# Gate matrix construction: eight-token groups shared between VectorE and GpSimd, with bf16 one-hots for the second key

A Trainium2 kernel in raw Bass, reviewed for correctness before it was run.

## The reference

~~~python
import math
import jax, jax.numpy as jnp
from jax import lax
import numpy as np
D_MODEL = 1024
BATCH = 1
SEQ = 1024
DEPTH = 1
DEC_BATCH = 8
DEC_SEQ = 4
PAST_LEN = 4096
PAGE_SIZE = 128
N_MEM = 256
EPS = 1e-6
A_HEADS = 8
A_KV_HEADS = 2
A_GROUP = A_HEADS // A_KV_HEADS
A_HD = 64
WINDOW = 128
A_BLOCK = 128
N_BUCKETS = 32
MAX_DISTANCE = 128
B_HEADS = 4
B_DK = 64
B_DV = 128
B_RANK = 16
B_TAU = 16.0
B_CHUNK = 64
C_HEADS = 4
C_HD = 128
P_HEADS = 8
P_NKEYS = 128
P_DKEY = 256
P_TOPK = 16
P_EXPERTS = P_NKEYS * P_NKEYS
P_BLOCK = 256
A_W = A_HEADS * A_HD
A_KVW = A_KV_HEADS * A_HD
B_KW = B_HEADS * B_DK
B_VW = B_HEADS * B_DV
C_W = C_HEADS * C_HD
N_BRANCH = 3
IN_SIZES = (A_W, A_KVW, A_KVW, B_KW, B_KW, B_VW, B_RANK, B_VW, C_W, N_BRANCH * D_MODEL)
IN_OFFSETS = [int(o) for o in np.cumsum(IN_SIZES)[:-1]]
IN_WIDTH = int(sum(IN_SIZES))
kernel_name = 'hybrid_swa_gla_mem_peer_step'
def rmsnorm(x, g):
    xf = x.astype(jnp.float32)
    y = xf * lax.rsqrt(jnp.mean(xf * xf, axis=-1, keepdims=True) + EPS)
    return (y * g.astype(jnp.float32)).astype(x.dtype)
def t5_bucket(dist):
    n = jnp.maximum(dist, 0)
    max_exact = N_BUCKETS // 2
    nf = jnp.maximum(n, 1).astype(jnp.float32)
    large = max_exact + (jnp.log(nf / max_exact) / math.log(MAX_DISTANCE / max_exact)
                         * (N_BUCKETS - max_exact)).astype(jnp.int32)
    large = jnp.minimum(large, N_BUCKETS - 1)
    return jnp.where(n < max_exact, n, large)
def rel_bias_heads(rel_bias, dist):
    q, s = dist.shape
    b = rel_bias.astype(jnp.float32)[t5_bucket(dist)]
    return jnp.transpose(b, (2, 0, 1)).reshape(A_KV_HEADS, A_GROUP, q, s)
def sink_probs(scores, valid, sinks):
    scores = jnp.where(valid, scores, -jnp.inf)
    m = jnp.maximum(jnp.max(scores, axis=-1), sinks)
    p = jnp.exp(scores - m[..., None])
    return p / (jnp.sum(p, axis=-1) + jnp.exp(sinks - m))[..., None]
def window_attn_prompt(q, k, v, sinks, rel_bias):
    B, T = q.shape[:2]
    nb = T // A_BLOCK
    qb = q.reshape(B, nb, A_BLOCK, A_KV_HEADS, A_GROUP, A_HD)
    kc = k.reshape(B, nb, A_BLOCK, A_KV_HEADS, A_HD)
    vc = v.reshape(B, nb, A_BLOCK, A_KV_HEADS, A_HD)
    prev = lambda t: jnp.pad(t[:, :-1], ((0, 0), (1, 0), (0, 0), (0, 0), (0, 0)))
    kb = jnp.concatenate([prev(kc), kc], axis=2)
    vb = jnp.concatenate([prev(vc), vc], axis=2)
    qi = jnp.arange(A_BLOCK)[:, None]
    kj = jnp.arange(2 * A_BLOCK)[None, :]
    dist = qi + A_BLOCK - kj
    band = (dist >= 0) & (dist < WINDOW)
    bias = rel_bias_heads(rel_bias, dist)
    in_cur = kj >= A_BLOCK
    snk = sinks.astype(jnp.float32).reshape(A_KV_HEADS, A_GROUP, 1)
    scale = A_HD ** -0.5
    def one_block(args):
        qblk, kblk, vblk, idx = args
        valid = band & ((idx > 0) | in_cur)
        s = jnp.einsum('bqkgd,bskd->bkgqs', qblk, kblk, preferred_element_type=jnp.float32) * scale + bias
        p = sink_probs(s, valid, snk)
        return jnp.einsum('bkgqs,bskd->bqkgd', p.astype(vblk.dtype), vblk)
    out = lax.map(one_block, (qb.swapaxes(0, 1), kb.swapaxes(0, 1), vb.swapaxes(0, 1), jnp.arange(nb)))
    return out.swapaxes(0, 1).reshape(B, T, A_W)
def window_attn_sample(q, k, v, k_cache, v_cache, sinks, rel_bias):
    B, T = q.shape[:2]
    wc = k_cache.shape[1]
    kk = jnp.concatenate([k_cache.astype(k.dtype), k], axis=1)
    vv = jnp.concatenate([v_cache.astype(v.dtype), v], axis=1)
    dist = (wc + jnp.arange(T))[:, None] - jnp.arange(wc + T)[None, :]
    valid = (dist >= 0) & (dist < WINDOW)
    bias = rel_bias_heads(rel_bias, dist)
    snk = sinks.astype(jnp.float32).reshape(A_KV_HEADS, A_GROUP, 1)
    qg = q.reshape(B, T, A_KV_HEADS, A_GROUP, A_HD)
    s = jnp.einsum('bqkgd,bskd->bkgqs', qg, kk, preferred_element_type=jnp.float32) * A_HD ** -0.5 + bias
    p = sink_probs(s, valid, snk)
    o = jnp.einsum('bkgqs,bskd->bqkgd', p.astype(vv.dtype), vv).reshape(B, T, A_W)
    return o, kk[:, -wc:], vv[:, -wc:]
def gla_chunk(S, inp):
    q, k, v, g = inp
    C = q.shape[1]
    b = jnp.cumsum(g, axis=1)
    o_inter = jnp.einsum('bthk,bhkv->bthv', q * jnp.exp(b), S)
    causal = jnp.tril(jnp.ones((C, C), dtype=bool))[None, :, :, None, None]
    decay = jnp.exp(jnp.where(causal, b[:, :, None] - b[:, None, :], -jnp.inf))
    attn = jnp.einsum('bthk,bshk,btshk->bhts', q, k, decay)
    o_intra = jnp.einsum('bhts,bshv->bthv', attn, v)
    b_last = b[:, -1]
    S_new = jnp.exp(b_last)[..., None] * S + jnp.einsum('bshk,bshv->bhkv', k * jnp.exp(b_last[:, None] - b), v)
    return S_new, o_inter + o_intra
def gla_branch(xq, xk, xv, xlr, xr, S0, w2, gbias, gn_g):
    B, T = xq.shape[:2]
    f32 = jnp.float32
    q = xq.reshape(B, T, B_HEADS, B_DK).astype(f32) * B_DK ** -0.5
    k = xk.reshape(B, T, B_HEADS, B_DK).astype(f32)
    v = xv.reshape(B, T, B_HEADS, B_DV).astype(f32)
    g = (jax.nn.log_sigmoid((xlr @ w2 + gbias).astype(f32)) / B_TAU).reshape(B, T, B_HEADS, B_DK)
    C = math.gcd(T, B_CHUNK)
    nc = T // C
    chunks = lambda t: t.reshape(B, nc, C, *t.shape[2:]).swapaxes(0, 1)
    S, o = lax.scan(gla_chunk, S0.astype(f32), (chunks(q), chunks(k), chunks(v), chunks(g)))
    o = o.swapaxes(0, 1).reshape(B, T, B_HEADS, B_DV)
    o = rmsnorm(o, gn_g).reshape(B, T, B_VW).astype(xr.dtype) * jax.nn.silu(xr)
    return o, S
def memory_kv(mem, norm_g, w_kv, knorm_g):
    B, N, _ = mem.shape
    mk, mv = jnp.split(rmsnorm(mem, norm_g) @ w_kv, 2, axis=-1)
    return rmsnorm(mk.reshape(B, N, C_HEADS, C_HD), knorm_g), mv.reshape(B, N, C_HEADS, C_HD)
def memory_attn(q, mk, mv):
    s = jnp.einsum('bthd,bnhd->bhtn', q, mk.astype(q.dtype), preferred_element_type=jnp.float32) * C_HD ** -0.5
    p = jax.nn.softmax(s, axis=-1)
    return jnp.einsum('bhtn,bnhd->bthd', p.astype(q.dtype), mv.astype(q.dtype))
def peer_ffn(xn, wq, k1, k2, u_tab, v_tab):
    B, T, D = xn.shape
    n = B * T
    nblk = -(-n // P_BLOCK)
    xt = jnp.pad(xn.reshape(n, D), ((0, nblk * P_BLOCK - n), (0, 0))).reshape(nblk, P_BLOCK, D)
    half = P_DKEY // 2
    k1f = k1.astype(jnp.float32)
    k2f = k2.astype(jnp.float32)
    def one_block(xb):
        q = (xb @ wq).astype(jnp.float32).reshape(P_BLOCK, P_HEADS, 2, half)
        s1 = jnp.einsum('thd,nd->thn', q[:, :, 0], k1f)
        s2 = jnp.einsum('thd,nd->thn', q[:, :, 1], k2f)
        v1, i1 = lax.top_k(s1, P_TOPK)
        v2, i2 = lax.top_k(s2, P_TOPK)
        cand = (v1[..., :, None] + v2[..., None, :]).reshape(P_BLOCK, P_HEADS, P_TOPK * P_TOPK)
        cidx = (i1[..., :, None] * P_NKEYS + i2[..., None, :]).reshape(P_BLOCK, P_HEADS, P_TOPK * P_TOPK)
        sc, sel = lax.top_k(cand, P_TOPK)
        eidx = jnp.take_along_axis(cidx, sel, axis=-1)
        gate = jax.nn.softmax(sc, axis=-1)
        hid = jnp.einsum('thkd,td->thk', u_tab[eidx], xb, preferred_element_type=jnp.float32)
        act = (jax.nn.gelu(hid, approximate=False) * gate).astype(xb.dtype)
        return jnp.einsum('thk,thkd->td', act, v_tab[eidx])
    out = lax.map(one_block, xt).reshape(nblk * P_BLOCK, D)[:n]
    return out.reshape(B, T, D)
def decoder_layer(x, p, rel_bias, mem_k, mem_v, win_k, win_v, gla_state):
    B, T, _ = x.shape
    xn = rmsnorm(x, p['norm1_g'])
    aq, ak, av, bq, bk, bv, blr, br, cq, gl = jnp.split(xn @ p['w_in'], IN_OFFSETS, axis=-1)
    aq = rmsnorm(aq.reshape(B, T, A_HEADS, A_HD), p['a_qnorm_g'])
    ak = rmsnorm(ak.reshape(B, T, A_KV_HEADS, A_HD), p['a_knorm_g'])
    av = av.reshape(B, T, A_KV_HEADS, A_HD)
    if win_k is None:
        oa = window_attn_prompt(aq, ak, av, p['a_sinks'], rel_bias)
        new_wk, new_wv = ak[:, -WINDOW:], av[:, -WINDOW:]
        gla_state = jnp.zeros((B, B_HEADS, B_DK, B_DV), jnp.float32)
    else:
        oa, new_wk, new_wv = window_attn_sample(aq, ak, av, win_k, win_v, p['a_sinks'], rel_bias)
    ob, new_S = gla_branch(bq, bk, bv, blr, br, gla_state, p['b_gate_w2'], p['b_gate_b'], p['b_gn_g'])
    cq = rmsnorm(cq.reshape(B, T, C_HEADS, C_HD), p['c_qnorm_g'])
    oc = memory_attn(cq, mem_k, mem_v).reshape(B, T, C_W)
    ga, gb, gc = jnp.split(jax.nn.sigmoid((gl + p['b_gates']).astype(jnp.float32)).astype(x.dtype), N_BRANCH, axis=-1)
    merged = ga * (oa @ p['w_br_a']) + gb * (ob @ p['w_br_b']) + gc * (oc @ p['w_br_c'])
    h = x + merged @ p['w_out']
    y = h + peer_ffn(rmsnorm(h, p['norm2_g']), p['peer_wq'], p['peer_k1'], p['peer_k2'], p['peer_u'], p['peer_v'])
    return y, new_wk, new_wv, new_S.astype(x.dtype)
def setup_inputs(seed: int = 0) -> dict:
    key = jax.random.key(seed)
    keys = jax.random.split(key, 40)
    ctr = [0]
    def nrm(shape, scale):
        k = keys[ctr[0]]
        ctr[0] += 1
        return jax.random.normal(k, shape, jnp.float32) * scale
    def gain(shape):
        return 1.0 + nrm(shape, 0.02)
    wc = min(WINDOW, PAST_LEN)
    L = DEPTH
    D = D_MODEL
    return {
        'x_prompt': nrm((BATCH, SEQ, D), 1.0),
        'x_sample': nrm((DEC_BATCH, DEC_SEQ, D), 1.0),
        'mem_prompt': nrm((BATCH, N_MEM, D), 1.0),
        'cache_win_k': nrm((L, DEC_BATCH, wc, A_KV_HEADS, A_HD), 1.0),
        'cache_win_v': nrm((L, DEC_BATCH, wc, A_KV_HEADS, A_HD), 1.0),
        'state_gla': nrm((L, DEC_BATCH, B_HEADS, B_DK, B_DV), 0.5),
        'cache_mem_k': nrm((L, DEC_BATCH, N_MEM, C_HEADS, C_HD), 1.0),
        'cache_mem_v': nrm((L, DEC_BATCH, N_MEM, C_HEADS, C_HD), 1.0),
        'norm1_g': gain((L, D)),
        'w_in': nrm((L, D, IN_WIDTH), D ** -0.5),
        'b_gates': nrm((L, N_BRANCH * D), 0.01),
        'a_qnorm_g': gain((L, A_HD)),
        'a_knorm_g': gain((L, A_HD)),
        'a_sinks': nrm((L, A_HEADS), 0.5),
        'rel_bias': nrm((N_BUCKETS, A_HEADS), 0.1),
        'b_gate_w2': nrm((L, B_RANK, B_KW), B_RANK ** -0.5),
        'b_gate_b': nrm((L, B_KW), 0.1),
        'b_gn_g': gain((L, B_DV)),
        'c_qnorm_g': gain((L, C_HD)),
        'c_knorm_g': gain((L, C_HD)),
        'mem_norm_g': gain((L, D)),
        'w_mem_kv': nrm((L, D, 2 * C_W), D ** -0.5),
        'w_br_a': nrm((L, A_W, D), A_W ** -0.5),
        'w_br_b': nrm((L, B_VW, D), B_VW ** -0.5),
        'w_br_c': nrm((L, C_W, D), C_W ** -0.5),
        'w_out': nrm((L, D, D), D ** -0.5),
        'norm2_g': gain((L, D)),
        'peer_wq': nrm((L, D, P_HEADS * P_DKEY), D ** -0.5),
        'peer_k1': nrm((L, P_NKEYS, P_DKEY // 2), (P_DKEY // 2) ** -0.5),
        'peer_k2': nrm((L, P_NKEYS, P_DKEY // 2), (P_DKEY // 2) ** -0.5),
        'peer_u': nrm((L, P_EXPERTS, D), D ** -0.5),
        'peer_v': nrm((L, P_EXPERTS, D), 0.5),
    }
def reference(x_prompt, x_sample, mem_prompt, cache_win_k, cache_win_v, state_gla, cache_mem_k, cache_mem_v,
              norm1_g, w_in, b_gates, a_qnorm_g, a_knorm_g, a_sinks, rel_bias, b_gate_w2, b_gate_b, b_gn_g,
              c_qnorm_g, c_knorm_g, mem_norm_g, w_mem_kv, w_br_a, w_br_b, w_br_c, w_out, norm2_g,
              peer_wq, peer_k1, peer_k2, peer_u, peer_v):
    y_p, y_s = x_prompt, x_sample
    wk_p, wv_p, s_p, mk_p, mv_p, wk_s, wv_s, s_s = [], [], [], [], [], [], [], []
    for l in range(DEPTH):
        p = dict(norm1_g=norm1_g[l], w_in=w_in[l], b_gates=b_gates[l], a_qnorm_g=a_qnorm_g[l],
                 a_knorm_g=a_knorm_g[l], a_sinks=a_sinks[l], b_gate_w2=b_gate_w2[l], b_gate_b=b_gate_b[l],
                 b_gn_g=b_gn_g[l], c_qnorm_g=c_qnorm_g[l], w_br_a=w_br_a[l], w_br_b=w_br_b[l],
                 w_br_c=w_br_c[l], w_out=w_out[l], norm2_g=norm2_g[l], peer_wq=peer_wq[l],
                 peer_k1=peer_k1[l], peer_k2=peer_k2[l], peer_u=peer_u[l], peer_v=peer_v[l])
        mk, mv = memory_kv(mem_prompt, mem_norm_g[l], w_mem_kv[l], c_knorm_g[l])
        y_p, nk, nv, ns = decoder_layer(y_p, p, rel_bias, mk, mv, None, None, None)
        wk_p.append(nk); wv_p.append(nv); s_p.append(ns); mk_p.append(mk); mv_p.append(mv)
        y_s, nk, nv, ns = decoder_layer(y_s, p, rel_bias, cache_mem_k[l], cache_mem_v[l],
                                        cache_win_k[l], cache_win_v[l], state_gla[l])
        wk_s.append(nk); wv_s.append(nv); s_s.append(ns)
    new_win_k_prompt = jnp.stack(wk_p)
    new_win_v_prompt = jnp.stack(wv_p)
    new_gla_prompt = jnp.stack(s_p)
    new_mem_k_prompt = jnp.stack(mk_p)
    new_mem_v_prompt = jnp.stack(mv_p)
    new_win_k_sample = jnp.stack(wk_s)
    new_win_v_sample = jnp.stack(wv_s)
    new_gla_sample = jnp.stack(s_s)
    return (y_p, y_s, new_win_k_prompt, new_win_v_prompt, new_gla_prompt, new_mem_k_prompt, new_mem_v_prompt,
            new_win_k_sample, new_win_v_sample, new_gla_sample)
_drawn_inputs = setup_inputs
def setup_inputs(seed=0):
    import zlib
    import numpy as np
    out = dict(_drawn_inputs(seed))
    spreads = {}
    factors = {'b_gates': 4.919,
     'a_qnorm_g': 3.951,
     'a_knorm_g': 9.142,
     'a_sinks': 64.0,
     'b_gn_g': 2.815,
     'c_qnorm_g': 7.132,
     'c_knorm_g': 2.914,
     'mem_norm_g': 2.931,
     'rel_bias': 7.777}
    for name, (base, spread) in spreads.items():
        noise = np.random.default_rng([zlib.crc32(name.encode()), seed]).standard_normal(out[name].shape)
        drawn = base * np.exp(spread * noise) if base else spread * noise
        out[name] = __import__('jax').numpy.asarray(drawn.astype(out[name].dtype))
    for name, factor in factors.items():
        out[name] = (out[name] * factor).astype(out[name].dtype)
    return out
~~~

## The kernel before

This version passed the check below.

Parts that the change does not touch are left out, as marked.

~~~python
from contextlib import ExitStack
import concourse.bass as bass
from concourse import mybir
F32 = mybir.dt.float32
F32R = mybir.dt.float32r
U32 = mybir.dt.uint32
ALU = mybir.AluOpType
ACT = mybir.ActivationFunctionType
AX = mybir.AxisListType.X
P = 128
D = 1024
KT = D // P
TP, NB, TS = 1024, 8, 4
T = TP + NB * TS
NMEM = 256
TM = T + NMEM
CH = T // 3
CHUNKS = [(c * CH, (c + 1) * CH) for c in range(3)]
BLK = TP // P
EPS = 1e-6
NEG = -1e30
QA, KA, QB, KB, RB, QC, NF = 0, 4, 5, 7, 9, 13, 17
WIN = 128
WK = WIN + TS
EXT = 384
GC = 64
HEADS, TOPK, NK = 8, 16, 128
NT = BLK + 1
TBG = 48
C_ID, C_BLK, C_IOTA, C_TRI, C_TRIS, C_OWN, C_SEL, C_HOT, C_END = 0, 128, 256, 384, 448, 480, 488, 496, 624
class Chain:
    def __init__(self, eng, sem, count=0):
        self.eng, self.sem, self.n = eng, sem, count
    def __call__(self, ins):
        ins.then_inc(self.sem, 1)
        self.n += 1
        self.eng.wait_ge(self.sem, self.n)
class Mem:
    pass
def tile_rows(t):
    return P if t < BLK else T - TP
def exact_product(pe, out, w, x, first, last):
    pe.matmul(out, w[0], x[0], start=first, stop=False)
    pe.matmul(out, w[0], x[1], start=False, stop=False)
    return pe.matmul(out, w[1], x[0], start=False, stop=last)
def load_small(nc, m, d, sem):
    loaded = sem("small_loaded")
    with nc.Block() as block:
        @block.sync
        def _(sp):
            n = 0
            def load(dst, src):
                nonlocal n
                sp.dma_start(dst, src).then_inc(loaded, 16)
                n += 16
            load(m.const[:], d["const"])
            load(m.norm1[:], d["norm1_g"])
            load(m.norm2[:], d["norm2_g"])
            load(m.memg[:], d["mem_norm_g"])
            for half in range(2):
                load(m.qg[64 * half:64 * half + 64, :], d["a_qnorm_g"])
                load(m.kg[64 * half:64 * half + 64, :], d["a_knorm_g"])
            load(m.cqg[:], d["c_qnorm_g"])
            load(m.ckg[:], d["c_knorm_g"])
            load(m.gng[:], d["b_gn_g"])
            load(m.gbias[:], d["b_gate_b"])
            load(m.gates_b[:], d["b_gates"])
            load(m.sink[:], d["a_sinks"].broadcast_to([P, 8]))
            for kv in range(2):
                src = bass.AP(tensor=d["a_sinks"].tensor, offset=4 * kv, ap=[[1, 4], [0, 32], [1, 1]])
                load(m.sink_s[:, kv:kv + 1], src)
# ... lines 72 to 79 left out
def bias_by_distance(nc, m, d, sem):
    with ExitStack() as ctx:
        ext = ctx.enter_context(nc.sbuf_tensor("ext", [8, EXT], F32))
        cleared, picked, ready, out, back = (sem(f"bias_{x}") for x in ("cleared", "picked", "ready", "out", "back"))
        with nc.Block() as block:
            @block.tensor
            def _(pe):
                pe.matmul(m.ps[0:8, 0, 0:WIN], m.relb[:], m.const[0:32, C_HOT:C_HOT + WIN],
                          start=True, stop=True).then_inc(picked, 1)
            @block.vector
            def _(dve):
# ... lines 91 to 95 left out
            def _(sp):
                sp.wait_ge(ready, 1)
                sp.dma_start(d["skew"], ext[:].unsqueeze(1).broadcast_to([8, P, EXT])).then_inc(out, 16)
                sp.wait_ge(out, 16)
                for h in range(8):
# ... lines 101 to 107 left out
def norm_features(nc, m, sem, tag, src, dst, parts, loads):
    width = src.shape[2]
    spans = [(a, min(a + CH, width)) for a in range(0, width, CH)]
    with ExitStack() as ctx:
        sq = ctx.enter_context(nc.sbuf_tensor(f"{tag}_sq", [P, 2, width], F32))
        root = ctx.enter_context(nc.sbuf_tensor(f"{tag}_root", [P, width], F32))
# ... lines 114 to 148 left out
def norm_and_split(nc, m, sem):
    spans = [(a, min(a + CH, T)) for a in range(0, T, CH)]
    with ExitStack() as ctx:
        sq = ctx.enter_context(nc.sbuf_tensor("n2_sq", [P, 2, T], F32))
        full = ctx.enter_context(nc.sbuf_tensor("n2_full", [P, 2, T], F32))
        root = ctx.enter_context(nc.sbuf_tensor("n2_root", [P, T], F32))
        squared, summed, rooted, inv, scaled, high, low = (
            sem(f"n2_{x}") for x in ("squared", "summed", "rooted", "inverted", "scaled", "high", "low"))
        with nc.Block() as block:
            @block.scalar
            def _(act):
# ... lines 160 to 167 left out
                for k in range(KT):
                    act.wait_ge(scaled, k + 1)
                    act.copy(m.hn[0][:, k, :], full[:, k % 2, :]).then_inc(high, 1)
            @block.tensor
            def _(pe):
# ... lines 173 to 194 left out
def project_memory(nc, m, d, sem):
    with ExitStack() as ctx:
        wk = ctx.enter_context(nc.sbuf_tensor("wmk", [P, 4, KT, P], F32))
        wv = ctx.enter_context(nc.sbuf_tensor("wmv", [P, KT, 512], F32))
        k_loaded, v_loaded, done, kept = (sem(f"mkv_{x}") for x in ("k_loaded", "v_loaded", "done", "kept"))
        with nc.Block() as block:
# ... lines 201 to 219 left out
            def _(act):
# ... lines 221 to 223 left out
                for c in range(2):
                    act.wait_ge(done, 5 + c)
                    act.copy(m.mv[:, c, :], m.ps[:, 4 + c, :]).then_inc(kept, 1)
                act.wait_ge(kept, 2)
                act.dma_start(d["out_mv"].rearrange("(c n) e -> n c e", c=2), m.mv[:]).then_inc(m.stored, 16)
def project(nc, m, d, sem):
    with ExitStack() as ctx:
        w = ctx.enter_context(nc.sbuf_tensor("w_ring", [P, 2, KT, P], F32))
        wv = ctx.enter_context(nc.sbuf_tensor("wv", [P, KT, 640], F32))
        wlr = ctx.enter_context(nc.sbuf_tensor("wlr", [P, KT, 16], F32))
        w_loaded = [sem("w_loaded0"), sem("w_loaded1")]
        done, kept, wv_loaded, wlr_loaded = (sem(f"proj_{x}") for x in ("done", "kept", "wv_loaded", "wlr_loaded"))
        with nc.Block() as block:
# ... lines 237 to 247 left out
            def _(pe):
                unit = 0
                def product(rows, width, lhs, rhs):
                    nonlocal unit
                    if unit >= 8:
                        pe.wait_ge(kept, unit - 7)
                    for k in range(KT):
                        mm = pe.matmul(m.ps[0:rows, unit % 8, 0:width], lhs(k), rhs(k), start=(k == 0),
# ... lines 256 to 271 left out
            def _(act):
                unit = 0
                def keep(dst, rows, width):
                    nonlocal unit
                    act.wait_ge(done, unit + 1)
                    act.copy(dst, m.ps[0:rows, unit % 8, 0:width]).then_inc(kept, 1)
                    unit += 1
                for n in range(NF):
# ... lines 280 to 283 left out
                for t in range(NT):
                    r = tile_rows(t)
                    keep(m.av[0:r, t, :], r, P)
                    keep(m.bv[0:r, t, :], r, 512)
                act.wait_ge(kept, unit)
                act.dma_start(d["out_wv"], m.av[:, BLK - 1, :]).then_inc(m.stored, 16)
                for b in range(NB):
# ... lines 291 to 303 left out
def norm_units(nc, m, sem, tag, units):
    with ExitStack() as ctx:
        sq = ctx.enter_context(nc.sbuf_tensor(f"{tag}_sq", [P, 4, CH], F32))
        rt = ctx.enter_context(nc.sbuf_tensor(f"{tag}_rt", [P, 4, CH], F32))
        squared, summed, rooted, inverted, scaled = (
            sem(f"{tag}_{x}") for x in ("squared", "summed", "rooted", "inverted", "scaled"))
        with nc.Block() as block:
# ... lines 311 to 327 left out
            def _(pe):
                for u, (x, ones, _, _) in enumerate(units):
                    w = x.shape[1]
                    pe.wait_ge(squared, u + 1)
                    if u >= 8:
                        pe.wait_ge(rooted, u - 7)
                    pe.matmul(m.ps[:, u % 8, 0:w], ones, sq[:, u % 4, 0:w], start=True, stop=True).then_inc(summed, 1)
            @block.vector
            def _(dve):
# ... lines 337 to 343 left out
def attend_prompt(nc, m, sem, windowed):
# ... lines 345 to 348 left out
    with ExitStack() as ctx:
        s = ctx.enter_context(nc.sbuf_tensor(f"{tag}_s", [P, 2, 4, 256], F32))
        pt = ctx.enter_context(nc.sbuf_tensor(f"{tag}_pt", [P, 2, 8, P], F32))
        st = ctx.enter_context(nc.sbuf_tensor(f"{tag}_stats", [P, 2, 6, 4], F32))
# ... lines 353 to 355 left out
        MAXI, NMAX, SUM, SINK, INV = range(5)
        def lo(n):
            return P if windowed and n == 0 else 0
        with nc.Block() as block:
            @block.tensor
            def _(pe):
                for u in range(len(units) + 1):
                    if u < len(units):
                        n, kv = units[u]
                        if u >= 2:
                            pe.wait_ge(based if windowed else expd, u - 1)
                        for j in range(4):
                            out = m.ps[:, 2 * (u % 2) + j // 2, (j % 2) * 256 + lo(n):(j % 2) * 256 + 256]
# ... lines 369 to 376 left out
                    if u >= 1:
# ... lines 378 to 382 left out
                        for j in range(4):
                            for c in range(lo(n) // P, 2):
                                i = 2 * j + c
                                mm = pe.transpose(m.ps[:, 4 + i // 4, (i % 4) * P:(i % 4) * P + P],
                                                  s[:, v % 2, j, c * P:c * P + P], ident)
                        mm.then_inc(turned, 1)
                        pe.wait_ge(pt_kept, v + 1)
                        if v >= 2:
                            pe.wait_ge(kept, v - 1)
                        for j in range(4):
                            cs = range(lo(n) // P, 2)
# ... lines 394 to 403 left out
            def _(dve):
                chain = Chain(dve, chained)
                for u in range(len(units) + 1):
                    if u < len(units):
# ... lines 408 to 412 left out
                        if u >= 2:
                            dve.wait_ge(turned, u - 1)
                        if windowed:
                            dve.scalar_tensor_tensor(x, raw, scale, m.bias[:, kv, :, a:256], ALU.mult,
# ... lines 417 to 423 left out
                        else:
                            chain(dve.tensor_reduce(z[:, MAXI, :], raw, AX, ALU.max))
                            dve.tensor_scalar(z[:, NMAX, :], z[:, MAXI, :], -scale, None, ALU.mult).then_inc(maxed, 1)
                    if u >= 1:
                        v = u - 1
# ... lines 429 to 437 left out
            def _(act):
                for u in range(len(units) + 1):
# ... lines 440 to 452 left out
                    if u >= 1:
                        v = u - 1
                        n, kv = units[v]
                        act.wait_ge(turned, v + 1)
                        if v >= 2:
                            act.wait_ge(summed, v - 1)
# ... lines 459 to 467 left out
                        act.copy(m.f[rows, q0:q0 + 4, n * P:n * P + P],
                                 m.ps[rows, 6 + v % 2, :].rearrange("p (j q) -> p j q", j=4)).then_inc(kept, 1)
def attend_memory_samples(nc, m, d, sem):
    scale = P ** -0.5
    with ExitStack() as ctx:
        kc = ctx.enter_context(nc.sbuf_tensor("sm_k", [P, 2, NB * NMEM], F32))
        vc = ctx.enter_context(nc.sbuf_tensor("sm_v", [P, NB, 512], F32))
        s = ctx.enter_context(nc.sbuf_tensor("sm_s", [P, NB, NMEM], F32))
        pt = kc[:, 0, :].rearrange("p (b r) -> p b r", r=P)
        st = ctx.enter_context(nc.sbuf_tensor("sm_stats", [P, 4], F32))
# ... lines 478 to 481 left out
        with nc.Block() as block:
# ... lines 483 to 496 left out
            def _(pe):
# ... lines 498 to 505 left out
                for i in range(16):
                    mm = pe.transpose(m.ps[:, 4 + i // 4, (i % 4) * P:(i % 4) * P + P], x[:, i * P:i * P + P],
                                      m.const[:, C_ID:C_ID + P])
                mm.then_inc(turned, 1)
                pe.wait_ge(pt_kept, 1)
                for q in range(2):
# ... lines 512 to 520 left out
            def _(dve):
# ... lines 522 to 529 left out
                chain(dve.tensor_reduce(st[:, 0:1], s[:].rearrange("p b k -> p (b k)"), AX, ALU.max))
                dve.tensor_scalar(st[:, 1:2], st[:, 0:1], -scale, None, ALU.mult).then_inc(maxed, 1)
                dve.wait_ge(expd, 1)
                chain(dve.reciprocal(st[:, 3:4], st[:, 2:3]))
                dve.tensor_scalar(s[:], s[:], st[:, 3:4], None, ALU.mult).then_inc(normed, 1)
            @block.scalar
            def _(act):
                act.wait_ge(maxed, 1)
                act.activation(s[:], s[:], ACT.Exp, bias=st[:, 1:2], scale=scale, accum_out=st[:, 2:3]).then_inc(expd, 1)
                act.wait_ge(turned, 1)
                act.copy(pt, m.ps[:, 4:8, :].rearrange("p b (i r) -> p (b i) r", i=4)).then_inc(pt_kept, 1)
                act.wait_ge(summed, 2)
                act.copy(m.f[:, QC:QC + 4, TP:T], m.ps[:, 0, 0:P].rearrange("p (h r) -> p h r", h=4))
def attend_window_samples(nc, m, d, sem):
    scale = 64 ** -0.5
    with ExitStack() as ctx:
        kk = ctx.enter_context(nc.sbuf_tensor("sw_k", [P, NB, WK], F32))
        cv = ctx.enter_context(nc.sbuf_tensor("sw_v", [P, NB, P], F32))
        q = ctx.enter_context(nc.sbuf_tensor("sw_q", [P, 4, 32], F32))
        s = ctx.enter_context(nc.sbuf_tensor("sw_s", [P, 2, NB, WK], F32))
        new = ctx.enter_context(nc.sbuf_tensor("sw_new", [P, 2, 32], F32))
        pt = ctx.enter_context(nc.sbuf_tensor("sw_pt", [P, 2, NB + 1, P], F32))
        st = ctx.enter_context(nc.sbuf_tensor("sw_stats", [P, 2, 6], F32))
# ... lines 553 to 555 left out
        with nc.Block() as block:
# ... lines 557 to 590 left out
            def _(pe):
# ... lines 592 to 600 left out
                for kv in range(2):
# ... lines 602 to 605 left out
                    for b in range(NB):
                        pe.transpose(m.ps[:, 4 * kv + b // 4, (b % 4) * P:(b % 4) * P + P], s[:, kv, b, 0:WIN], ident)
                    pe.transpose(m.ps[0:32, 4 * kv + 2, 0:P], new[:, kv, :], ident).then_inc(turned, 1)
                    pe.wait_ge(pt_kept, kv + 1)
                    for b in range(NB):
                        pe.matmul(m.ps[rows, 4 * kv + 3, 0:P], cv[:, b, rows], pt[:, kv, b, :], start=(b == 0), stop=False)
                    pe.matmul(m.ps[rows, 4 * kv + 3, 0:P], m.av[0:32, BLK, rows], pt[0:32, kv, NB, :], start=False,
                              stop=True).then_inc(summed, 1)
            @block.scalar
            def _(act):
# ... lines 616 to 619 left out
                for kv in range(2):
                    rows = slice(64 * kv, 64 * kv + 64)
                    act.wait_ge(turned, kv + 1)
                    act.copy(pt[:, kv, 0:NB, :],
                             m.ps[:, 4 * kv:4 * kv + 2, :].rearrange("p b (i r) -> p (b i) r", i=4))
# ... lines 625 to 627 left out
def prepare_gla(nc, m, g, d, sem):
    zed, done, chained, a_done, b_done, x_done = (sem(f"gla_{x}") for x in ("zed", "done", "chained", "abs", "exp", "ln"))
    tmp_done = sem("gla_tmp")
    with ExitStack() as ctx:
        z = ctx.enter_context(nc.sbuf_tensor("gla_z", [P, 2, T], F32))
        l = ctx.enter_context(nc.sbuf_tensor("gla_l", [P, 2, T], F32))
        scan = ctx.enter_context(nc.sbuf_tensor("gla_scan", [P, T], F32))
        scan_loaded = sem("gla_scan_loaded")
        with nc.Block() as block:
            @block.sync
            def _(sp):
                sp.dma_start(scan[:], d["scan"].broadcast_to([P, T])).then_inc(scan_loaded, 16)
            @block.tensor
            def _(pe):
                for j in range(2):
                    for c, (a, e) in enumerate(CHUNKS):
                        pe.matmul(m.ps[:, 3 * j + c, 0:CH], m.w2[:, j * P:j * P + P], m.lr[:, a:e],
                                  start=True, stop=True).then_inc(zed, 1)
            @block.scalar
            def _(act):
# ... lines 648 to 714 left out
def turn_keys(nc, m, g, sem):
    turned, kept = sem("turn_turned"), sem("turn_kept")
    with nc.Block() as block:
        @block.tensor
        def _(pe):
            for t in range(NT):
                r = tile_rows(t)
                if t >= 8:
                    pe.wait_ge(kept, t - 7)
                for j in range(2):
                    mm = pe.transpose(m.ps[0:r, t % 8, j * P:j * P + P], g.kl[:, j, t * P:t * P + r],
                                      m.const[:, C_ID:C_ID + P])
                mm.then_inc(turned, 1)
        @block.scalar
        def _(act):
            for t in range(NT):
                r = tile_rows(t)
                act.wait_ge(turned, t + 1)
                act.copy(g.kt[0:r, t, :], m.ps[0:r, t % 8, 0:256]).then_inc(kept, 1)
def gla_prompt(nc, m, g, d, sem):
    with ExitStack() as ctx:
        state = ctx.enter_context(nc.sbuf_tensor("gla_state", [P, 3, 2, P], F32))
        at = ctx.enter_context(nc.sbuf_tensor("gla_at", [P, 2, 2, GC], F32))
# ... lines 738 to 740 left out
        with nc.Block() as block:
            @block.tensor
            def _(pe):
# ... lines 744 to 769 left out
                for n in range(BLK):
# ... lines 771 to 774 left out
                    if n >= 1:
                        pe.wait_ge(copied, n)
                    for half in range(2):
                        rows = slice(64 * half, 64 * half + 64)
# ... lines 779 to 784 left out
                    if n >= 1:
                        pe.wait_ge(kept, n)
                    for half in range(2):
                        c = 2 * n + half
# ... lines 789 to 797 left out
            def _(dve):
# ... lines 799 to 809 left out
                for n in range(BLK):
                    for half in range(2):
# ... lines 812 to 820 left out
                        ins.then_inc(advanced, 1)
                    dve.wait_ge(copied, n + 1)
                    for e, dst in enumerate((g.aq, g.kl)):
                        x = dst[:, :, n * P:n * P + P]
                        ins = dve.tensor_tensor(x, x, m.ps[:, 4 + e, 0:256].rearrange("p (j t) -> p j t", j=2), ALU.add)
                    ins.then_inc(kept, 1)
                    if n + 1 < BLK:
                        mask(n + 1)
            @block.scalar
            def _(act):
                for n in range(BLK):
                    act.wait_ge(inner, n + 1)
                    act.wait_ge(outer, 2 * n + 2)
                    for half in range(2):
                        for e, dst in enumerate((g.aq, g.kl)):
                            a = n * P + half * GC
                            ins = act.copy(dst[:, :, a:a + GC],
                                           m.ps[:, 2 + half, e * P:e * P + P].rearrange("p (j t) -> p j t", j=2))
                    ins.then_inc(copied, 1)
            @block.sync
            def _(sp):
# ... lines 842 to 844 left out
def gla_samples(nc, m, g, d, sem):
    with ExitStack() as ctx:
        s0 = ctx.enter_context(nc.sbuf_tensor("glas_s0", [P, 2, NB, P], F32))
        vm = ctx.enter_context(nc.sbuf_tensor("glas_vm", [32, NB, 512], F32))
        at = ctx.enter_context(nc.sbuf_tensor("glas_at", [32, 2, 2, 32], F32))
# ... lines 850 to 853 left out
        with nc.Block() as block:
# ... lines 855 to 901 left out
            def _(dve):
# ... lines 903 to 908 left out
                dve.tensor_tensor(vm[:], m.bv[0:32, BLK, :].unsqueeze(1).broadcast_to([32, NB, 512]), own,
                                  ALU.mult).then_inc(split, 1)
                dve.wait_ge(copied, 1)
                dve.wait_ge(outer, 1)
                for e, dst in enumerate((g.aq, g.kl)):
# ... lines 914 to 925 left out
            def _(act):
                act.wait_ge(inner, 1)
                act.wait_ge(outer, 1)
                for e, dst in enumerate((g.aq, g.kl)):
                    ins = act.copy(dst[:, :, cols], m.ps[:, 2, e * 64:e * 64 + 64].rearrange("p (j t) -> p j t", j=2))
                ins.then_inc(copied, 1)
def finish_gla(nc, m, g, d, sem):
    units = [((g.aq, g.kl)[h % 2][:, h // 2, a:z], m.ones[:], P, m.gng) for h in range(4) for a, z in CHUNKS]
    norm_units(nc, m, sem, "glan", units)
    sig, gated = sem("silu_sigmoid"), sem("silu_gated")
    with ExitStack() as ctx:
        x = ctx.enter_context(nc.sbuf_tensor("silu_x", [P, 2, T], F32))
# ... lines 938 to 953 left out
def merge(nc, m, d, sem):
    first = (QA, RB, QC)
    with ExitStack() as ctx:
        w = ctx.enter_context(nc.sbuf_tensor("wm_ring", [P, 2, 36, P], F32))
        sg = ctx.enter_context(nc.sbuf_tensor("merge_sg", [P, 4, CH], F32))
# ... lines 959 to 1007 left out
def project_out(nc, m, d, sem):
    with ExitStack() as ctx:
        w = ctx.enter_context(nc.sbuf_tensor("wo_ring", [P, 2, KT, P], F32))
# ... lines 1011 to 1042 left out
def choose_experts(nc, m, d, sem):
    NEGK = -3e38
    with ExitStack() as ctx:
        def sb(name, shape, dt=F32):
            return ctx.enter_context(nc.sbuf_tensor(name, shape, dt))
# ... lines 1048 to 1066 left out
        with nc.Block() as block:
# ... lines 1068 to 1113 left out
            @block.gpsimd
            def _(pool):
                for n in range(2 * HEADS):
                    pool.wait_ge(w_high, n + 1)
                    pool.tensor_tensor(w[1][:, n % 2], raw[:], w[0][:, n % 2].bitcast(F32), ALU.subtract).then_inc(w_low, 1)
            @block.scalar
            def _(act):
                def round_weights(n):
                    if n < 2 * HEADS:
                        act.wait_ge(w_loaded, 16 * (n + 1))
                        if n >= 2:
                            act.wait_ge(projected, n - 1)
                        act.copy(w[0][:, n % 2], raw[:]).then_inc(w_high, 1)
                def keep_scores(n):
                    if n >= 2:
                        act.wait_ge(sc_used, n - 1)
                    for g in range(3):
# ... lines 1131 to 1133 left out
                        act.copy(sc[0:r, n % 2, 4 * g:4 * g + k, :],
                                 m.ps[0:r, 6 + u % 2, 0:k * NK].rearrange("p (t k) -> p t k", k=NK)).then_inc(sc_kept, 1)
                def keep_queries(n):
                    act.wait_ge(projected, n + 1)
# ... lines 1138 to 1154 left out
            def _(dve):
# ... lines 1156 to 1181 left out
                for h in range(HEADS):
                    for s in range(2):
                        dve.wait_ge(sc_kept, 3 * (2 * h + s + 1))
                        best16(lambda t: sc[0:tile_rows(t), s, t, :],
                               lambda t, i: top[0:tile_rows(t), s, t, 8 * i:8 * i + 8],
                               lambda t, i: idx[0:tile_rows(t), s, t, 8 * i:8 * i + 8], tiles)
                        after(0)
                        dve.tensor_copy(idf[:, s], idx[:, s]).then_inc(sc_used, 1)
                    for t in tiles:
                        r = tile_rows(t)
                        step(dve.tensor_tensor(cand[0:r, t], top[0:r, 0, t, :].unsqueeze(2).broadcast_to([r, TOPK, TOPK]),
                                               top[0:r, 1, t, :].unsqueeze(1).broadcast_to([r, TOPK, TOPK]), ALU.add))
                    after(0)
                    if h >= 1:
                        dve.wait_ge(expd, h)
                        gate_sums(h - 1, dve, step, after)
                    best16(lambda t: cand[0:tile_rows(t), t].rearrange("p a b -> p (a b)"),
                           lambda t, i: best[0:tile_rows(t), t, 8 * i:8 * i + 8],
                           lambda t, i: pos[0:tile_rows(t), t, 8 * i:8 * i + 8], tiles)
                    after(0)
                    dve.tensor_tensor(expo[:], best[:], best[:, :, 0:1].broadcast_to([P, NT, TOPK]), ALU.subtract).then_inc(centred, 1)
                    step(dve.tensor_scalar(half[:, 0], pos[:], 4, None, ALU.logical_shift_right))
                    step(dve.tensor_scalar(half[:, 1], pos[:], 15, None, ALU.bitwise_and))
                    after(0)
                    step(dve.tensor_copy(halff[:], half[:]))
                    after(0)
                    iota = m.const[:, C_IOTA:C_IOTA + TOPK].unsqueeze(1).unsqueeze(1).broadcast_to([P, NT, TOPK, TOPK])
                    for s, dst in enumerate((m.e1, m.e2)):
                        step(dve.tensor_tensor(cand[:], halff[:, s].unsqueeze(3).broadcast_to([P, NT, TOPK, TOPK]), iota,
                                               ALU.is_equal))
                        after(0)
                        step(dve.tensor_tensor(cand[:], cand[:],
                                               idf[:, s].unsqueeze(2).broadcast_to([P, NT, TOPK, TOPK]), ALU.mult))
                        after(0)
                        step(dve.tensor_reduce(dst[:, :, h * TOPK:h * TOPK + TOPK], cand[:], AX, ALU.add))
                        after(0)
                dve.wait_ge(expd, HEADS)
                gate_sums(HEADS - 1, dve, step, after)
def build_gate_matrix(nc, m, d, sem):
    with ExitStack() as ctx:
        def sb(name, shape, dt=F32):
            return ctx.enter_context(nc.sbuf_tensor(name, shape, dt))
        turned_in = sb("gm_in", [P, 3, T])
        RING = 8
        hot = sb("gm_hot", [P, RING, P])
        wgt = sb("gm_wgt", [P, RING, P])
        out = sb("gm_out", [P, 2, NK, TBG])
        turned, t_kept, made, used, copied = (sem(f"gm_{x}") for x in ("turned", "kept", "made", "used", "copied"))
        stored = [sem("gm_stored0"), sem("gm_stored1")]
        srcs = (m.e1, m.e2, m.gate)
        iota = m.const[:, C_IOTA:C_IOTA + NK]
        with nc.Block() as block:
            @block.tensor
            def _(pe):
                for s in range(3):
                    for t in range(NT):
                        r, u = tile_rows(t), s * NT + t
                        if u >= 8:
                            pe.wait_ge(t_kept, u - 7)
                        pe.transpose(m.ps[:, u % 8, 0:r], srcs[s][0:r, t, :],
                                     m.const[0:r, C_ID:C_ID + r]).then_inc(turned, 1)
            @block.scalar
            def _(act):
                for s in range(3):
                    for t in range(NT):
                        r, u = tile_rows(t), s * NT + t
                        act.wait_ge(turned, u + 1)
                        act.copy(turned_in[:, s, t * P:t * P + r], m.ps[:, u % 8, 0:r]).then_inc(t_kept, 1)
        GROUPS = TBG // 4
        with nc.Block() as block:
            @block.vector
            def _(dve):
                def group(g, first, q):
                    if not first:
                        dve.wait_ge(used, g - 1)
                    for i in range(4):
                        t = 4 * g + i
                        col = bass.ds(t, 1) if not isinstance(t, int) else slice(t, t + 1)
                        dve.tensor_scalar(hot[:, 4 * q + i, :], iota, turned_in[:, 0, col], None, ALU.is_equal)
                        ins = dve.tensor_scalar(wgt[:, 4 * q + i, :], iota, turned_in[:, 1, col], turned_in[:, 2, col],
                                                ALU.is_equal, ALU.mult)
                    ins.then_inc(made, 1)
                group(0, True, 0)
                group(1, True, 1)
                with dve.Fori(1, T // 8) as i:
                    group(2 * i, False, 0)
                    group(2 * i + 1, False, 1)
            @block.tensor
            def _(pe):
                def group(g, first, q):
                    pe.wait_ge(made, g + 1)
                    if not first:
                        pe.wait_ge(copied, g - 1)
                    for i in range(4):
                        mm = pe.matmul(m.ps[:, q, i * P:i * P + P], hot[:, 4 * q + i, :], wgt[:, 4 * q + i, :],
                                       start=True, stop=True)
                    mm.then_inc(used, 1)
                group(0, True, 0)
                group(1, True, 1)
                with pe.Fori(1, T // 8) as i:
                    group(2 * i, False, 0)
                    group(2 * i + 1, False, 1)
            @block.scalar
            def _(act):
                for blk in range(T // TBG):
                    if blk >= 2:
                        act.wait_ge(stored[blk % 2], 16 * (blk // 2))
                    with act.Fori(0, GROUPS // 2) as i:
                        for q in range(2):
                            g = 2 * i + q
                            act.wait_ge(used, g + (blk * GROUPS + 1))
                            act.copy(out[:, blk % 2, :, bass.ds(4 * g, 4)].rearrange("p n t -> p t n"),
                                     m.ps[:, q, :].rearrange("p (t n) -> p t n", t=4)).then_inc(copied, 1)
            @block.sync
            def _(sp):
                for blk in range(T // TBG):
                    sp.wait_ge(copied, GROUPS * (blk + 1))
                    sp.dma_start(d["gates"][blk], out[:, blk % 2]).then_inc(stored[blk % 2], 16)
                for i in range(2):
                    sp.wait_ge(stored[i], 16 * (T // TBG // 2))
def run_experts(nc, m, d, sem):
    GR = 2
    LAST = NK // GR - 1
    with ExitStack() as ctx:
        def sb(name, shape, dt=F32):
            return ctx.enter_context(nc.sbuf_tensor(name, shape, dt))
        u_raw = sb("x_u", [P, KT, P])
        u = (sb("x_u_high", [P, GR, KT, P], F32R), sb("x_u_low", [P, GR, KT, P], F32R))
        v_raw = [m.xn[:, 4 * i:4 * i + 4, T:TM] for i in range(GR)]
        v = (sb("x_v_high", [P, GR, D], F32R), sb("x_v_low", [P, GR, D], F32R))
        gates = sb("x_g", [P, T // TBG, GR, TBG])
        act = sb("x_act", [P, GR, T])
        split = (sb("x_act_high", [P, 2, GR, T], F32R), sb("x_act_low", [P, 2, GR, T], F32R))
        u_loaded, g_loaded = sem("x_u_loaded"), sem("x_g_loaded")
        v_loaded = [sem(f"x_v_loaded{i}") for i in range(GR)]
        hidden, gelu_done, gated, act_high, act_low, u_high, u_low, v_high, v_low, multiplied, added = (
            sem(f"x_{x}") for x in ("hidden", "gelu", "gated", "act_high", "act_low", "u_high", "u_low", "v_high",
                                    "v_low", "multiplied", "added"))
        def all_groups(eng, group):
            group(0, 0, True, False, False)
            group(1, 1, False, True, False)
            with eng.Fori(1, LAST // 2) as i:
                group(2 * i, 0, False, False, False)
                group(2 * i + 1, 1, False, False, False)
            group(LAST - 1, 0, False, False, False)
            group(LAST, 1, False, False, True)
        with nc.Block() as block:
            @block.sync
            def _(sp):
                def load_v(n, i, early):
                    if not early:
                        sp.wait_ge(v_low, n - 1)
                    sp.dma_start(v_raw[i], d["v"][bass.ds(n, 1)].rearrange("o p (k e) -> p (o k) e", k=4)).then_inc(v_loaded[i], 16)
                def group(g, p, first, second, last):
                    for i in range(GR):
                        n = g * GR + i
                        if not (first and i == 0):
                            sp.wait_ge(u_low, n)
                        sp.dma_start(u_raw[:], d["u"][bass.ds(n, 1)].rearrange("o p k n -> p (o k) n")).then_inc(u_loaded, 16)
                        if i == 0:
                            if not first:
# ... lines 1343 to 1385 left out
            def _(sc):
                def round_u(n, i, first=False):
                    sc.wait_ge(u_loaded, 16 * (n + 1))
                    if not first:
                        sc.wait_ge(hidden, 3 * (n - 1))
                    sc.copy(u[0][:, i], u_raw[:]).then_inc(u_high, 1)
                def round_act(g, p, i, early):
                    sc.wait_ge(gated, GR * g + i + 1)
                    if not early:
                        sc.wait_ge(multiplied, 24 * (g - 1))
                    sc.copy(split[0][:, p, i], act[:, i]).then_inc(act_high, 1)
                def round_v(g, i, first):
                    sc.wait_ge(v_loaded[i], 16 * (g + 1))
                    if not first:
                        sc.wait_ge(multiplied, 24 * g)
                    sc.copy(v[0][:, i].rearrange("p (k e) -> p k e", k=4), v_raw[i]).then_inc(v_high, 1)
                def gelu(n, i, first):
                    if not first:
                        sc.wait_ge(act_low, n - 1)
                    for c, (a, z) in enumerate(CHUNKS):
                        sc.wait_ge(hidden, 3 * n + c + 1)
                        sc.activation(act[:, i, a:z], m.ps[:, 3 * i + c, 0:CH], ACT.Gelu).then_inc(gelu_done, 1)
                def group(g, p, first, second, last):
                    n = GR * g
                    round_u(n + 1, 1, first)
# ... lines 1411 to 1425 left out
            @block.gpsimd
            def _(pool):
                def group(g):
                    pool.wait_ge(g_loaded, 16 * (g + 1))
                    for i in range(GR):
                        pool.wait_ge(gelu_done, 3 * (g * GR + i) + 3)
                        x = act[:, i].rearrange("p (b t) -> p b t", t=TBG)
                        pool.tensor_tensor(x, x, gates[:, :, i], ALU.mult).then_inc(gated, 1)
                with pool.Fori(0, NK // GR) as g:
                    group(g)
            @block.vector
            def _(dve):
# ... lines 1438 to 1449 left out
                def add_outputs(g):
                    for x in range(24):
# ... lines 1452 to 1454 left out
                        dve.tensor_tensor(m.x2[:, j, a:z], m.x2[:, j, a:z], m.ps[:, 6 + x % 2, 0:CH], ALU.add).then_inc(added, 1)
                def group(g, p, first, second, last):
                    n = GR * g
                    rest_u(n + 1, 1)
# ... lines 1459 to 1481 left out
def build(nc, d, until=99):
    with ExitStack() as ctx:
        m = Mem()
        signals, handles = ExitStack(), []
        def sem(name):
            handles.append(signals.enter_context(nc.semaphore(name)))
# ... lines 1488 to 1496 left out
        def sb(stack, name, shape, dt=F32):
            return stack.enter_context(nc.sbuf_tensor(name, shape, dt))
        m.ps = ctx.enter_context(nc.psum_tensor("ps", [P, 8, 512], F32))
# ... lines 1500 to 1504 left out
        m.stored = ctx.enter_context(nc.semaphore("stored"))
# ... lines 1506 to 1633 left out
OUTS = {
# ... lines 1635 to 1637 left out
SCRATCH = {"skew": (8, P, EXT), "gates": (T // TBG, NK, NK, TBG)}
def declare(nc, arrays):
    t = {name: nc.dram_tensor(f"in_{name}", x.shape, F32, kind="ExternalInput").ap() for name, x in arrays.items()}
    t.update({name: nc.dram_tensor(name, shape, F32, kind="ExternalOutput").ap() for name, shape in OUTS.items()})
    t.update({name: nc.dram_tensor(name, shape, F32).ap() for name, shape in SCRATCH.items()})
# ... lines 1643 to 1666 left out
~~~

## The change

The gate matrix was built four tokens at a time by small per-token `tensor_scalar` calls on VectorE. The new version compares a whole group of eight tokens in one broadcast `tensor_tensor` per key. The second key's one-hot is laid out in bf16 with tokens innermost, so that VectorE can run it in a packed mode. GpSimd multiplies that one-hot by the gate, TensorE fills four PSUM banks in rotation, and ScalarE evacuates one bank per four tokens.

~~~diff
--- before.py
+++ after.py
@@ -2,8 +2,9 @@
 import concourse.bass as bass
 from concourse import mybir
 F32 = mybir.dt.float32
 F32R = mybir.dt.float32r
+BF16 = mybir.dt.bfloat16
 U32 = mybir.dt.uint32
 ALU = mybir.AluOpType
 ACT = mybir.ActivationFunctionType
 AX = mybir.AxisListType.X
@@ -25,8 +26,9 @@
 EXT = 384
 GC = 64
 HEADS, TOPK, NK = 8, 16, 128
 NT = BLK + 1
+G8 = 8
 TBG = 48
 C_ID, C_BLK, C_IOTA, C_TRI, C_TRIS, C_OWN, C_SEL, C_HOT, C_END = 0, 128, 256, 384, 448, 480, 488, 496, 624
 class Chain:
     def __init__(self, eng, sem, count=0):
@@ -1220,14 +1222,16 @@
 def build_gate_matrix(nc, m, d, sem):
     with ExitStack() as ctx:
         def sb(name, shape, dt=F32):
             return ctx.enter_context(nc.sbuf_tensor(name, shape, dt))
-        turned_in = sb("gm_in", [P, 3, T])
-        RING = 8
-        hot = sb("gm_hot", [P, RING, P])
-        wgt = sb("gm_wgt", [P, RING, P])
+        key1, key2, gate = sb("gm_key1", [P, T]), sb("gm_key2", [P, T], BF16), sb("gm_gate", [P, T])
+        turned_in = (key1, key2, gate)
+        iota2 = sb("gm_iota", [P, NK, G8], BF16)
+        hot1, wgt = sb("gm_hot1", [P, 2, G8, NK]), sb("gm_wgt", [P, 2, G8, NK])
+        hot2 = sb("gm_hot2", [P, 2, NK, G8], BF16)
         out = sb("gm_out", [P, 2, NK, TBG])
-        turned, t_kept, made, used, copied = (sem(f"gm_{x}") for x in ("turned", "kept", "made", "used", "copied"))
+        turned, t_kept, hot1_made, hot2_made, weighted, used, copied = (
+            sem(f"gm_{x}") for x in ("turned", "kept", "hot1_made", "hot2_made", "weighted", "used", "copied"))
         stored = [sem("gm_stored0"), sem("gm_stored1")]
         srcs = (m.e1, m.e2, m.gate)
         iota = m.const[:, C_IOTA:C_IOTA + NK]
         with nc.Block() as block:
@@ -1245,58 +1249,73 @@
                 for s in range(3):
                     for t in range(NT):
                         r, u = tile_rows(t), s * NT + t
                         act.wait_ge(turned, u + 1)
-                        act.copy(turned_in[:, s, t * P:t * P + r], m.ps[:, u % 8, 0:r]).then_inc(t_kept, 1)
-        GROUPS = TBG // 4
-        with nc.Block() as block:
-            @block.vector
-            def _(dve):
-                def group(g, first, q):
-                    if not first:
-                        dve.wait_ge(used, g - 1)
-                    for i in range(4):
-                        t = 4 * g + i
-                        col = bass.ds(t, 1) if not isinstance(t, int) else slice(t, t + 1)
-                        dve.tensor_scalar(hot[:, 4 * q + i, :], iota, turned_in[:, 0, col], None, ALU.is_equal)
-                        ins = dve.tensor_scalar(wgt[:, 4 * q + i, :], iota, turned_in[:, 1, col], turned_in[:, 2, col],
-                                                ALU.is_equal, ALU.mult)
-                    ins.then_inc(made, 1)
+                        act.copy(turned_in[s][:, t * P:t * P + r], m.ps[:, u % 8, 0:r]).then_inc(t_kept, 1)
+            @block.vector
+            def _(dve):
+                dve.tensor_copy(iota2[:], iota.unsqueeze(2).broadcast_to([P, NK, G8]))
+        GROUPS = TBG // G8
+        with nc.Block() as block:
+            def all_groups(eng, group):
                 group(0, True, 0)
                 group(1, True, 1)
-                with dve.Fori(1, T // 8) as i:
+                with eng.Fori(1, T // G8 // 2) as i:
                     group(2 * i, False, 0)
                     group(2 * i + 1, False, 1)
-            @block.tensor
-            def _(pe):
+            @block.vector
+            def _(dve):
                 def group(g, first, q):
-                    pe.wait_ge(made, g + 1)
+                    cols = bass.ds(G8 * g, G8)
                     if not first:
-                        pe.wait_ge(copied, g - 1)
-                    for i in range(4):
-                        mm = pe.matmul(m.ps[:, q, i * P:i * P + P], hot[:, 4 * q + i, :], wgt[:, 4 * q + i, :],
-                                       start=True, stop=True)
-                    mm.then_inc(used, 1)
-                group(0, True, 0)
-                group(1, True, 1)
-                with pe.Fori(1, T // 8) as i:
-                    group(2 * i, False, 0)
-                    group(2 * i + 1, False, 1)
+                        dve.wait_ge(weighted, g - 1)
+                    dve.tensor_tensor(hot2[:, q], iota2[:], key2[:, cols].unsqueeze(1).broadcast_to([P, NK, G8]),
+                                      ALU.is_equal).then_inc(hot2_made, 1)
+                    if not first:
+                        dve.wait_ge(used, 2 * (g - 1))
+                    dve.tensor_tensor(hot1[:, q], iota.unsqueeze(1).broadcast_to([P, G8, NK]),
+                                      key1[:, cols].unsqueeze(2).broadcast_to([P, G8, NK]),
+                                      ALU.is_equal).then_inc(hot1_made, 1)
+                all_groups(dve, group)
+            @block.gpsimd
+            def _(pool):
+                def group(g, first, q):
+                    cols = bass.ds(G8 * g, G8)
+                    pool.wait_ge(hot2_made, g + 1)
+                    if not first:
+                        pool.wait_ge(used, 2 * (g - 1))
+                    pool.tensor_tensor(wgt[:, q], hot2[:, q].rearrange("p n t -> p t n"),
+                                       gate[:, cols].unsqueeze(2).broadcast_to([P, G8, NK]),
+                                       ALU.mult).then_inc(weighted, 1)
+                all_groups(pool, group)
+            @block.tensor
+            def _(pe):
+                def group(g, first, q):
+                    pe.wait_ge(hot1_made, g + 1)
+                    pe.wait_ge(weighted, g + 1)
+                    for b in range(2):
+                        if not first:
+                            pe.wait_ge(copied, 2 * (g - 2) + b + 1)
+                        for i in range(4):
+                            mm = pe.matmul(m.ps[:, 2 * q + b, i * P:i * P + P], hot1[:, q, 4 * b + i, :],
+                                           wgt[:, q, 4 * b + i, :], start=True, stop=True)
+                        mm.then_inc(used, 1)
+                all_groups(pe, group)
             @block.scalar
             def _(act):
                 for blk in range(T // TBG):
                     if blk >= 2:
                         act.wait_ge(stored[blk % 2], 16 * (blk // 2))
                     with act.Fori(0, GROUPS // 2) as i:
-                        for q in range(2):
-                            g = 2 * i + q
-                            act.wait_ge(used, g + (blk * GROUPS + 1))
-                            act.copy(out[:, blk % 2, :, bass.ds(4 * g, 4)].rearrange("p n t -> p t n"),
-                                     m.ps[:, q, :].rearrange("p (t n) -> p t n", t=4)).then_inc(copied, 1)
+                        for bank in range(4):
+                            u = 4 * i + bank
+                            act.wait_ge(used, u + (2 * blk * GROUPS + 1))
+                            act.copy(out[:, blk % 2, :, bass.ds(4 * u, 4)].rearrange("p n t -> p t n"),
+                                     m.ps[:, bank, :].rearrange("p (t n) -> p t n", t=4)).then_inc(copied, 1)
             @block.sync
             def _(sp):
                 for blk in range(T // TBG):
-                    sp.wait_ge(copied, GROUPS * (blk + 1))
+                    sp.wait_ge(copied, 2 * GROUPS * (blk + 1))
                     sp.dma_start(d["gates"][blk], out[:, blk % 2]).then_inc(stored[blk % 2], 16)
                 for i in range(2):
                     sp.wait_ge(stored[i], 16 * (T // TBG // 2))
 def run_experts(nc, m, d, sem):
~~~

## The check

The check is the build for the chip, then a run in the instruction-level simulator with its race detector on. The run must end, and the outputs must be finite and agree with the reference within bounds. The ways it can end:

A. it passes
B. a data race: two accesses to the same memory (SBUF, PSUM or DRAM) that nothing orders, a PSUM bank conflict among them
C. a semaphore race: a wait that different increments can meet, or an increment or clear that is not ordered with a wait and can change what the wait sees
D. deadlock or hang: instructions wait on each other for ever, whether the build finds the cycle, the simulator stops, or the run times out
E. NaN or inf turns up in an output or on the way
F. wrong values: finite, but they differ from the reference by more than the check allows
G. a read of memory that was never written or still holds another tile's data, or an access out of bounds
H. the build refuses the kernel: no space, an operand or instruction that the hardware rules do not allow, or a check of the builder such as low-precision accumulation
I. the chip stops the program with an error

## The review, before the run

Trip counts. T = 1056, so there are 132 groups of eight. `all_groups` runs groups 0 and 1, then `Fori(1, 66)` gives groups 2 to 131. The last column slice is 8·131 to 1056, which is in bounds. TensorE raises `used` twice per group, 264 in all. ScalarE does 22 blocks × 3 trips × 4 banks = 264 copies.

`hot2[:, q]`: VectorE writes it and GpSimd reads it after `pool.wait_ge(hot2_made, g + 1)`. Before reuse, `dve.wait_ge(weighted, g - 1)` means groups 0 to g-2 have been multiplied. That is exactly the previous user of the slot.

`hot1[:, q]`: VectorE writes it and TensorE reads it after `hot1_made >= g + 1`. Reuse waits on `used >= 2 * (g - 1)`, which both halves of group g-2 satisfy.

`wgt[:, q]`: GpSimd writes it and TensorE reads it after `weighted >= g + 1`. Reuse has the same `used` bound. Safe.

PSUM: unit U = 2g + b goes to bank 2q + b = U % 4. TensorE waits for `copied >= 2 * (g - 2) + b + 1`, the copy of unit U - 4 from the same bank. ScalarE waits for `used >= u + 12·blk + 1`. Since 12·blk is a multiple of 4, its local `bank` is the global one. The increment sits on the fourth matmul, so no bank is read while it is being written.

`start=True` on four column ranges of one bank clears written-bits only. Nothing accumulates afterwards, as before.

`out`: `ds(4 * u, 4)` with u from 0 to 11 covers all 48 columns. SP waits for 12 copies per block. `stored[blk % 2] >= 16 * (blk // 2)` is exactly the number of earlier stores from that half. Safe.

Deadlock: VectorE's group g needs GpSimd and TensorE only at g-2. GpSimd needs the current one-hot and TensorE at g-2. TensorE needs the current operands and ScalarE at g-2. There is no cycle. Each new semaphore has one producer, so no foreign increment can satisfy a wait.

First block: `iota2` is written by a `tensor_copy` with no increment, and the block's end is all that orders it before the loop. The old code relied on the same for its last eight `turned_in` copies. `attend_memory_samples` also ends a block with an `act.copy` into `m.f` that raises no semaphore.

Layout: `hot2` is [key, token], and GpSimd reads it as `"p n t -> p t n"` against `gate` broadcast over keys. `hot1` supplies output rows (key 1) and `wgt` supplies columns (key 2), as before. The DRAM block layout is unchanged.

Numerics: keys are integers 0 to 127, exact in bf16. The one-hot is 0 or 1. The gate, the product and the matmul operands remain fp32, so no precision is lost.

Operand legality: `bass.ds` with a Python integer already occurs in `run_experts` at group 0. Broadcast `tensor_tensor` is used in `choose_experts`. GpSimd touches SBUF only. All operands start at partition 0. The bf16-by-fp32 `tensor_tensor` on GpSimd is new here, but nothing shown forbids it.

Least trusted place: SBUF space. The old buffers took 12672 + 4096 + 4096 + 49152 = 70016 bytes per partition. The new ones take 10560 + 2048 + 8192 + 8192 + 4096 + 49152 = 82240, which is 12224 more.

Also live are the `m.hn` pair (67584), `m.e1`, `m.e2` and `m.gate` (13824), probably `m.xn` with `m.x2` inside it (41984), and constants of roughly 3 KB. That gives about 210 KB against about 208 KiB (some 212,800 bytes) left after the descriptor scratch (the Trainium skill, "SBUF — State Buffer"). It fits only if `m.bias` and the memory keys are released by then, and the allocations in `build` are not shown. This is the one suspicion that no visible line closes.

Chances: A 78%, B 4%, C 1%, D 2%, E 1%, F 2%, G 1%, H 10%, I 1%.
Forecast: A.

## The result

The version passed the check.

## Which parts matter

Each of these was run through the same check:

- the change without its part at lines 1290 to 1298 (from `for q in range(2):`) of the kernel before: failed with a data race ("PsumBankConflict: PSUM bank conflict (core 0): PE WRITE(ps) and the earlier Activation READ(ps) both use PSUM bank 0, partitions 0-31, and nothing orders them: the earlier instruction is Activation instruction #656 and engine PE is only synchronized with Activation instructions through #654. Two engines may not access one 2048-byte PSUM bank within the same 32-partition quadrant at the same time, reads included and whether or not their bytes overlap (here partitions 0-127 on Activation and 0-127 on PE): the bank is one single-ported RAM per partition and")

## Why

The change moves two boundaries at once: a PSUM unit is now half a group, and GpSimd sits between VectorE and TensorE. It holds because every count was changed to match.

**PSUM banks.** This is the place where the one run with a part left out failed.
- TensorE numbers its units U = 2g + b and writes bank `2 * q + b`, which is U % 4. Before reusing a bank it runs `pe.wait_ge(copied, 2 * (g - 2) + b + 1)`, that is, U - 3 copies. Those include copy U - 4, the last reader of that bank.
- ScalarE reads `m.ps[:, bank, :]` after `act.wait_ge(used, u + (2 * blk * GROUPS + 1))`. With GROUPS = 6 the base is 12 per block, a multiple of 4, so its banks follow the same order.

With the part from `for q in range(2):` (lines 1290 to 1298) left out, the old evacuation stays, and so does SP's old wait for `GROUPS * (blk + 1)`. The evacuation then takes 6 copies per block and visits only banks 0 and 1. Unit 4 on TensorE writes bank 0 after `copied` reaches 1, while the third old copy also reads bank 0. One increment no longer means "the bank that comes next is free". The run failed on this kind of pair: a PE write against an Activation read in bank 0 that "nothing orders".

The old loop would also have made 132 copies in all, while TensorE's last wait asks for 260. That run stopped at the race, so the later starvation was not run.

**One-hot slots.** `hot2` is rewritten after `dve.wait_ge(weighted, g - 1)`, which covers groups 0 to g-2. `hot1` and `wgt` are rewritten after `used` reaches `2 * (g - 1)`, both halves of group g-2. Keeping the old bound `g - 1` against the doubled `used` would have let a slot be overwritten while TensorE still read it (not run).

**Output blocks.** SP waits for `2 * GROUPS * (blk + 1)`, 12 copies per block. Without the factor 2 the store could start with half of the first block missing (not run with the new evacuation; the run above kept the old count together with the old evacuation and stopped at the bank conflict).

**Progress.** Each engine waits on the current group's or block's inputs or on use two groups or two blocks back, so there is no cycle. `used` and `copied` each end at 264.

**Numbers.** The second key passes through bf16, which holds every integer from 0 to 127 exactly. The gate, `wgt` and both matmul operands stay fp32.

**Space.** The buffers of `build_gate_matrix` grow by 12224 bytes per partition. The pass shows that they fit, not with how much to spare.

The evidence does not settle what the end of a block emits. `iota2` is written without an increment in the first block and read in the second, and the lines of `nc.Block` are not printed. The race detector accepted that order. Nothing shown measures whether the new version is faster.

## On a chip

The Trainium skill's page "VectorE: DVE Perf Modes" reports stale reads in measured cases where a VectorE instruction reads what the VectorE instruction just before it wrote, with no semaphore between them under the default ordering mode, so `iota2` rests on whatever the end of the first block emits, which the printed code does not show. The semaphore counts rest on the code and carry over. How the mixed bf16 and fp32 multiply on GpSimd behaves in silicon is covered by nothing shown.

## The review in hindsight

The forecast was right. The deciding step was numbering PSUM units across engines: "unit U = 2g + b goes to bank 2q + b = U % 4", matched to "the copy of unit U - 4 from the same bank". The run with the old evacuation kept fails in exactly this relation, so the review put its work on a place that carries the result.

The remaining doubt was SBUF space, which the review named its least trusted place; H got 10%. The growth of 12224 bytes was counted correctly, but the total of about 210 KB leaned on guesses about tensors allocated in lines left out. The pass closes that doubt; the printed code could not.

On `iota2` the review argued from precedent: the old code's last eight `turned_in` copies also had only the block's end behind them. That holds by count, since TensorE's last wait on `t_kept` is 19 of 27. It is sound support from a version that passed, though it does not show the mechanism.

## What to carry to other kernels

When a change makes a unit of work smaller or adds banks, renumber the units once and check every wait on that semaphore against the new number, in all engines together. A producer's new counts with a consumer's old loop gave a PSUM bank conflict here, because the consumer's later copies still read a bank that the producer's count took to be free. On PSUM, judge the accesses of two engines by bank and 32-partition quadrant: reads count, and disjoint bytes do not help.
